# HGRN phase: deferred ScalarE post-processing of background projections, and moved weight-split and flush points

A Trainium2 kernel in Tile, reviewed for correctness before it was run.

## The reference

~~~python
import math
import jax, jax.numpy as jnp
from jax import lax
import numpy as np
D_MODEL = 1024
BATCH = 1
SEQ = 512
DEPTH = 2
N_MIXERS = 2
N_SSD_LAYERS = (DEPTH + 1) // 2
N_HGRN_LAYERS = DEPTH // 2
SSD_EXPAND = 2
SSD_D_INNER = SSD_EXPAND * D_MODEL
SSD_HEAD_DIM = 64
SSD_N_HEADS = SSD_D_INNER // SSD_HEAD_DIM
SSD_N_GROUPS = 4
SSD_HEADS_PER_GROUP = SSD_N_HEADS // SSD_N_GROUPS
SSD_D_STATE = 128
SSD_CONV_WIDTH = 4
SSD_CHUNK = 128
SSD_BC_DIM = SSD_N_GROUPS * SSD_D_STATE
SSD_CONV_DIM = SSD_D_INNER + 2 * SSD_BC_DIM
SSD_IN_DIM = SSD_D_INNER + SSD_CONV_DIM + SSD_N_HEADS
HGRN_EXPAND = 128
HGRN_N_HEADS = D_MODEL // HGRN_EXPAND
HGRN_HEAD_V = D_MODEL // HGRN_N_HEADS
HGRN_CHUNK = 64
HGRN_IN_DIM = 4 * D_MODEL
D_FF = 4 * D_MODEL
PLE_DIM = 256
DEEPNORM_ALPHA = (2.0 * DEPTH) ** 0.25
DEEPNORM_BETA = (8.0 * DEPTH) ** -0.25
LN_EPS = 1e-5
RMS_EPS = 1e-5
kernel_name = "hybrid_ssd_hgrn2_deepnorm_trunk"
def layer_norm(x, g, b):
    xf = x.astype(jnp.float32)
    mu = jnp.mean(xf, axis=-1, keepdims=True)
    xc = xf - mu
    var = jnp.mean(xc * xc, axis=-1, keepdims=True)
    y = xc * lax.rsqrt(var + LN_EPS) * g.astype(jnp.float32) + b.astype(jnp.float32)
    return y.astype(x.dtype)
def rms_norm(x, w):
    xf = x.astype(jnp.float32)
    return xf * lax.rsqrt(jnp.mean(xf * xf, axis=-1, keepdims=True) + RMS_EPS) * w.astype(jnp.float32)
def causal_depthwise_conv(u, w, b):
    k, c = w.shape
    out = lax.conv_general_dilated(u, w[:, None, :].astype(u.dtype), window_strides=(1,),
                                   padding=[(k - 1, 0)], dimension_numbers=('NWC', 'WIO', 'NWC'),
                                   feature_group_count=c)
    return out + b
def segsum_exp(a):
    t = a.shape[-1]
    cs = jnp.cumsum(a, axis=-1)
    seg = cs[..., :, None] - cs[..., None, :]
    mask = jnp.tril(jnp.ones((t, t), dtype=bool))
    return jnp.exp(jnp.where(mask, seg, -jnp.inf))
def ssd_mixer(u, w_in, conv_w, conv_b, dt_bias, a_log, d_skip, norm_w, w_out):
    bsz, seq, _ = u.shape
    nc = seq // SSD_CHUNK
    g_, r_, p_, n_ = SSD_N_GROUPS, SSD_HEADS_PER_GROUP, SSD_HEAD_DIM, SSD_D_STATE
    zxbcdt = u @ w_in
    z, xbc, dt = jnp.split(zxbcdt, [SSD_D_INNER, SSD_D_INNER + SSD_CONV_DIM], axis=-1)
    xbc = jax.nn.silu(causal_depthwise_conv(xbc, conv_w, conv_b))
    xs, bm, cm = jnp.split(xbc, [SSD_D_INNER, SSD_D_INNER + SSD_BC_DIM], axis=-1)
    xs = xs.astype(jnp.float32).reshape(bsz, nc, SSD_CHUNK, g_, r_, p_)
    bm = bm.astype(jnp.float32).reshape(bsz, nc, SSD_CHUNK, g_, n_)
    cm = cm.astype(jnp.float32).reshape(bsz, nc, SSD_CHUNK, g_, n_)
    dt = jax.nn.softplus(dt.astype(jnp.float32) + dt_bias.astype(jnp.float32))
    a = -jnp.exp(a_log.astype(jnp.float32))
    dt = dt.reshape(bsz, nc, SSD_CHUNK, g_, r_)
    da = dt * a.reshape(g_, r_)
    xdt = xs * dt[..., None]
    a_cs = jnp.cumsum(da, axis=2)
    decay = segsum_exp(jnp.moveaxis(da, 2, -1))
    cb = jnp.einsum('bclgn,bcsgn->bcgls', cm, bm)
    y_diag = jnp.einsum('bcgls,bcgrls,bcsgrp->bclgrp', cb, decay, xdt)
    decay_to_end = jnp.exp(a_cs[:, :, -1:] - a_cs)
    states = jnp.einsum('bclgn,bclgr,bclgrp->bcgrpn', bm, decay_to_end, xdt)
    chunk_decay = jnp.exp(a_cs[:, :, -1])
    def step(h, inp):
        st, dec = inp
        return h * dec[..., None, None] + st, h
    h0 = jnp.zeros((bsz, g_, r_, p_, n_), jnp.float32)
    _, prev = lax.scan(step, h0, (jnp.moveaxis(states, 1, 0), jnp.moveaxis(chunk_decay, 1, 0)))
    prev = jnp.moveaxis(prev, 0, 1)
    y_off = jnp.einsum('bclgn,bcgrpn,bclgr->bclgrp', cm, prev, jnp.exp(a_cs))
    y = y_diag + y_off + d_skip.astype(jnp.float32).reshape(g_, r_)[:, :, None] * xs
    y = y.reshape(bsz, seq, SSD_D_INNER) * jax.nn.silu(z.astype(jnp.float32))
    y = rms_norm(y.reshape(bsz, seq, g_, SSD_D_INNER // g_), norm_w.reshape(g_, SSD_D_INNER // g_))
    y = y.reshape(bsz, seq, SSD_D_INNER).astype(u.dtype)
    return y @ w_out
def hgrn2_mixer(u, w_in, lb, norm_w, w_out):
    bsz, seq, _ = u.shape
    nc = seq // HGRN_CHUNK
    h_, k_dim, v_dim, c_ = HGRN_N_HEADS, HGRN_EXPAND, HGRN_HEAD_V, HGRN_CHUNK
    q, fz, v, g = jnp.split(u @ w_in, 4, axis=-1)
    fz = fz.astype(jnp.float32)
    lb = lb.astype(jnp.float32)
    log_f = jnp.logaddexp(jnp.log(lb), jnp.log1p(-lb) + jax.nn.log_sigmoid(fz))
    k = (1.0 - lb) * jax.nn.sigmoid(-fz)
    def chunked(t, d):
        return jnp.moveaxis(t.astype(jnp.float32).reshape(bsz, nc, c_, h_, d), 1, 0)
    qc, kc, vc = chunked(q, k_dim), chunked(k, k_dim), chunked(v, v_dim)
    b_cs = jnp.cumsum(chunked(log_f, k_dim), axis=2)
    mask = jnp.tril(jnp.ones((c_, c_), dtype=bool))[None, :, :, None, None]
    def step(s_prev, inp):
        q_, kk, v_, b_ = inp
        diff = b_[:, :, None] - b_[:, None, :]
        dec = jnp.exp(jnp.where(mask, diff, -jnp.inf))
        scores = jnp.einsum('blhk,bshk,blshk->bhls', q_, kk, dec)
        o = jnp.einsum('bhls,bshv->blhv', scores, v_) + jnp.einsum('blhk,bhkv->blhv', q_ * jnp.exp(b_), s_prev)
        b_last = b_[:, -1]
        s_new = jnp.exp(b_last)[..., None] * s_prev + jnp.einsum(
            'bshk,bshv->bhkv', kk * jnp.exp(b_last[:, None] - b_), v_)
        return s_new, o
    s0 = jnp.zeros((bsz, h_, k_dim, v_dim), jnp.float32)
    _, o = lax.scan(step, s0, (qc, kc, vc, b_cs))
    o = jnp.moveaxis(o, 0, 1).reshape(bsz, seq, h_, v_dim)
    o = rms_norm(o, norm_w).reshape(bsz, seq, D_MODEL) * jax.nn.silu(g.astype(jnp.float32))
    return o.astype(u.dtype) @ w_out
def sq_relu_mlp(h, w1, w2):
    a = jax.nn.relu(h @ w1)
    return (a * a) @ w2
def setup_inputs(seed: int = 0) -> dict:
    key = jax.random.key(seed)
    ks = jax.random.split(key, 20)
    f32 = jnp.float32
    nrm = lambda k, shape, s: jax.random.normal(k, shape, f32) * s
    x = jax.random.normal(ks[0], (BATCH, SEQ, D_MODEL), f32)
    p = jax.random.normal(ks[1], (DEPTH, BATCH, SEQ, PLE_DIM), f32)
    ssd_w_in = nrm(ks[2], (N_SSD_LAYERS, D_MODEL, SSD_IN_DIM), D_MODEL ** -0.5)
    ssd_conv_w = nrm(ks[3], (N_SSD_LAYERS, SSD_CONV_WIDTH, SSD_CONV_DIM), SSD_CONV_WIDTH ** -0.5)
    ssd_conv_b = nrm(ks[4], (N_SSD_LAYERS, SSD_CONV_DIM), 0.02)
    dt0 = jnp.exp(jax.random.uniform(ks[5], (N_SSD_LAYERS, SSD_N_HEADS), f32,
                                     math.log(1e-3), math.log(1e-1)))
    ssd_dt_bias = dt0 + jnp.log(-jnp.expm1(-dt0))
    ssd_a_log = jnp.log(jax.random.uniform(ks[6], (N_SSD_LAYERS, SSD_N_HEADS), f32, 1.0, 16.0))
    ssd_d = 1.0 + nrm(ks[7], (N_SSD_LAYERS, SSD_N_HEADS), 0.02)
    ssd_norm_w = 1.0 + nrm(ks[8], (N_SSD_LAYERS, SSD_D_INNER), 0.02)
    ssd_w_out = nrm(ks[9], (N_SSD_LAYERS, SSD_D_INNER, D_MODEL), SSD_D_INNER ** -0.5 * DEEPNORM_BETA)
    hgrn_w_in = nrm(ks[10], (N_HGRN_LAYERS, D_MODEL, HGRN_IN_DIM), D_MODEL ** -0.5)
    hgrn_lower_bounds = nrm(ks[11], (N_HGRN_LAYERS, D_MODEL), 0.1)
    hgrn_norm_w = 1.0 + nrm(ks[12], (N_HGRN_LAYERS, HGRN_HEAD_V), 0.02)
    hgrn_w_out = nrm(ks[13], (N_HGRN_LAYERS, D_MODEL, D_MODEL), D_MODEL ** -0.5 * DEEPNORM_BETA)
    ln_g = 1.0 + nrm(ks[14], (DEPTH, 2, D_MODEL), 0.02)
    ln_b = nrm(ks[15], (DEPTH, 2, D_MODEL), 0.02)
    mlp_w1 = nrm(ks[16], (DEPTH, D_MODEL, D_FF), D_MODEL ** -0.5)
    mlp_w2 = nrm(ks[17], (DEPTH, D_FF, D_MODEL), D_FF ** -0.5 * DEEPNORM_BETA)
    ple_w_proj = nrm(ks[18], (DEPTH, PLE_DIM, D_MODEL), PLE_DIM ** -0.5)
    ple_w_gate = nrm(ks[19], (DEPTH, D_MODEL, D_MODEL), D_MODEL ** -0.5)
    return {"x": x, "p": p, "ssd_w_in": ssd_w_in, "ssd_conv_w": ssd_conv_w, "ssd_conv_b": ssd_conv_b,
            "ssd_dt_bias": ssd_dt_bias, "ssd_a_log": ssd_a_log, "ssd_d": ssd_d, "ssd_norm_w": ssd_norm_w,
            "ssd_w_out": ssd_w_out, "hgrn_w_in": hgrn_w_in, "hgrn_lower_bounds": hgrn_lower_bounds,
            "hgrn_norm_w": hgrn_norm_w, "hgrn_w_out": hgrn_w_out, "ln_g": ln_g, "ln_b": ln_b,
            "mlp_w1": mlp_w1, "mlp_w2": mlp_w2, "ple_w_proj": ple_w_proj, "ple_w_gate": ple_w_gate}
def reference(x, p, ssd_w_in, ssd_conv_w, ssd_conv_b, ssd_dt_bias, ssd_a_log, ssd_d, ssd_norm_w,
              ssd_w_out, hgrn_w_in, hgrn_lower_bounds, hgrn_norm_w, hgrn_w_out, ln_g, ln_b,
              mlp_w1, mlp_w2, ple_w_proj, ple_w_gate):
    lbs = jnp.cumsum(jax.nn.softmax(hgrn_lower_bounds.astype(jnp.float32), axis=0), axis=0)
    lbs = lbs - lbs[0:1]
    for i in range(DEPTH):
        j = i // N_MIXERS
        if i % N_MIXERS == 0:
            mix = ssd_mixer(x, ssd_w_in[j], ssd_conv_w[j], ssd_conv_b[j], ssd_dt_bias[j], ssd_a_log[j],
                            ssd_d[j], ssd_norm_w[j], ssd_w_out[j])
        else:
            mix = hgrn2_mixer(x, hgrn_w_in[j], lbs[j], hgrn_norm_w[j], hgrn_w_out[j])
        h = layer_norm(DEEPNORM_ALPHA * x + mix, ln_g[i, 0], ln_b[i, 0])
        h = layer_norm(DEEPNORM_ALPHA * h + sq_relu_mlp(h, mlp_w1[i], mlp_w2[i]), ln_g[i, 1], ln_b[i, 1])
        x = h + jax.nn.sigmoid(h @ ple_w_gate[i]) * (p[i] @ ple_w_proj[i])
    return x
_drawn_inputs = setup_inputs
def setup_inputs(seed=0):
    import zlib
    import numpy as np
    out = dict(_drawn_inputs(seed))
    spreads = {}
    factors = {'ssd_conv_b': 6.429, 'ssd_d': 8.0, 'ssd_norm_w': 8.0, 'hgrn_norm_w': 8.0}
    for name, (base, spread) in spreads.items():
        noise = np.random.default_rng([zlib.crc32(name.encode()), seed]).standard_normal(out[name].shape)
        drawn = base * np.exp(spread * noise) if base else spread * noise
        out[name] = __import__('jax').numpy.asarray(drawn.astype(out[name].dtype))
    for name, factor in factors.items():
        out[name] = (out[name] * factor).astype(out[name].dtype)
    return out
~~~

## The kernel before

This version passed the check below.

Parts that the change does not touch are left out, as marked.

~~~python
from contextlib import ExitStack
import numpy as np
import concourse.bass as bass
from concourse import mybir
from concourse._compat import with_exitstack
F32 = mybir.dt.float32
F32R = mybir.dt.float32r
U8 = mybir.dt.uint8
AF = mybir.ActivationFunctionType
ALU = mybir.AluOpType
PSUM = bass.MemoryType.PSUM
P = 128
T = 512
NCH = 4
D = 1024
DI = 2048
NG = 4
FF = 4096
PLE = 256
ALPHA = 4.0 ** 0.25
EPS = 1e-5
LEAD = 100
RAWS = 3
FIRST = 1000
SOON = 40
EARLY = 60
PERIODS = ("TTTTTTTT",) + 3 * ("TTQTQTQTQTQTQTQ",) + ("QQQQQQQ",)
SUMS = (60, 300, 300, 300)
JOBS = "q2 q3 v2 q4 q5 q6 q7 v3 o".split()
FILL = (2.94, 1.15, 1.35, 1.95, 2.22)
VALUE_SUMS = 60
STEPS = (2.0, 2.0, 1.4, 1.33)
AHEAD = 6.0
READY = 4
LAST = 0.78
CONSTS = dict(ident=P, triu=P, eps=1, convw=96, convb=24, dskip=16, snw=16, dtc=2, hlb=8, hnw=1)
@with_exitstack
def trunk(ctx: ExitStack, tc, a):
    nc = tc.nc
    pool = lambda name, bufs, **kw: ctx.enter_context(tc.tile_pool(name=name, bufs=bufs, **kw))
# ... lines 41 to 57 left out
    def mk(p, shape, tag, dt=F32, **kw):
        return p.tile(list(shape), dt, tag=tag, name=nm(tag), **kw)
    def f32(t):
        return t.bitcast(F32)
    two = dict(xs=2, sz=2, cv=2, cm=2, cbm=2)
    mlp = dict(r=8, blk=2, sg=2)
    bufs = dict(ssd=dict(two, ss=2), mlp0=mlp, hgrn=dict(two, xs=4, sz=4, cv=4, y=2, pv=2, btok=2, sc=2, scb=2, qd=2), mlp1=mlp)
    phase = []
    def begin(name):
# ... lines 67 to 69 left out
        phase.append(tc.tile_pool(name=name, bufs=1, reuse_waits="tile"))
        phase.append(phase[0].__enter__())
        phase.reverse()
        phase.append(bufs[name])
    def tmp(tag, shape, dt=F32):
        return mk(phase[0], shape, tag, dt, bufs=phase[2].get(tag, 1))
# ... lines 76 to 162 left out
    def layer_norm(i, c, gb, sums=None):
# ... lines 164 to 166 left out
        if sums is None:
# ... lines 168 to 170 left out
            nc.vector.bn_aggr(mv, st.rearrange("p a b -> p (a b)"))
            nc.scalar.activation(sd, mv[:, 1:2], AF.Sqrt, bias=eps)
        else:
            nc.vector.tensor_scalar(mv[:, 0:1], sums[:, c, 0:1], sums[:, c, 1:2], -1.0 / D, ALU.add, ALU.mult)
            sq = mk(sm, [P, 2], "lnsq")
            for h in range(2):
                nc.scalar.activation(
                    tmp("cbm" if i == 2 else "sg", [P, T]), src[:, h * 512 : (h + 1) * 512], AF.Square, bias=mv[:, 0:1], accum_out=sq[:, h : h + 1]
                )
            nc.vector.tensor_add(mv[:, 1:2], sq[:, 0:1], sq[:, 1:2])
            nc.scalar.activation(sd, mv[:, 1:2], AF.Sqrt, scale=1.0 / D, bias=eps)
        rs = mk(sm, [P, 1], "lnrs")
        nc.vector.reciprocal(rs, sd)
# ... lines 184 to 186 left out
    def transpose_split(src, dst, c):
        sl = slice(c * P, (c + 1) * P)
        for q in range(2):
# ... lines 190 to 198 left out
            yield
    def out_part(units, n, xs, c, h, first, scale, last=False, sums=None):
        sl = slice(c * P, (c + 1) * P)
        ps = bank(psj, "pj")
# ... lines 203 to 207 left out
        with tc.high_priority(offset=SOON if last else 0):
            if scale is not None:
                nc.vector.scalar_tensor_tensor(d, ps, scale[:, c : c + 1], d, ALU.mult, ALU.add)
            elif first:
                nc.vector.scalar_tensor_tensor(d, d, ALPHA, ps, ALU.mult, ALU.add)
            elif sums is not None:
                nc.vector.tensor_tensor_reduce(d, ps, d, 1.0, 0.0, ALU.add, ALU.add, sums[:, c, h : h + 1])
            else:
                nc.vector.tensor_add(d, ps, d)
    def out_project(w, xs, first, after=None, turned=None, sums=None, scale=None):
        if after is not None:
            units = [unit(w[i]) for i in range(4)]
            for c in range(NCH):
                for h in range(2):
                    out_part(units[2 * h : 2 * h + 2], 4, xs, c, h, first, scale, True, sums)
                after(c)
                for _ in turned(c):
                    pass
        else:
            for h in range(2):
                units = [unit(w[2 * h + i]) for i in range(2)]
                for c in range(NCH):
                    out_part(units, 4, xs, c, h, first, scale)
    def norm(i):
        gb = ln_params(i)
# ... lines 233 to 273 left out
    def block_product(w, blk, lead, first, after=None, turns=None, sums=None):
# ... lines 275 to 277 left out
        def product(x, f, name, start, i, j, turns=None):
# ... lines 279 to 282 left out
            for c in range(2):
                ps = banks[name][c]
                sl = slice(c * P, (c + 1) * P)
                for k in range(4):
# ... lines 287 to 290 left out
                    if turns and (c, k) in ((0, 3), (1, 1)):
                        next(turns)
                d = acc[:, 2 - 2 * i + c, j * 512 : (j + 1) * 512]
                with tc.high_priority(offset=SOON if after else 0):
# ... lines 295 to 317 left out
    def mlp_and_gate(layer, h_s, last):
        w1, w2 = a[f"w1_{layer}"], a[f"w2_{layer}"]
        blocks = {}
        def hidden(g):
# ... lines 322 to 326 left out
            for p in range(2):
                tiles = [4 * (2 * g + r) + 2 * p + i for r in range(2) for i in range(2)]
                us = []
                if g == p == 0:
                    for m in tiles:
                        us.append((unit(w1[m]), bank(psj, "pj")))
                        project(us[-1][0], h_s, us[-1][1], tok=slice(0, 256))
                zs = []
                for r in range(2):
                    z = mk(w4, [P, 2, T], "ab"[r])
                    for i in range(2):
# ... lines 338 to 344 left out
                        if i == 1:
                            nc.scalar.activation(z, z, AF.Square)
                            zs.append(z)
                            if r == 1:
                                half_blocks(blocks[g], *zs, p)
                        yield
        for g, period in enumerate(PERIODS):
            if g < 4:
                tiles = hidden(g)
            if g > 0:
# ... lines 355 to 362 left out
                w = [[[w2[8 * g - 8 + 4 * i + 2 * j + u] for u in range(2)] for j in range(2)] for i in range(2)]
                products = block_product(w, blocks.pop(g - 1), SUMS[g - 1], g == 1, *((after, turned(0), sums) if g == 4 else ()))
            for op in period:
                next(tiles if op == "T" else products)
        x_n = None if last else Split(8)
        rows = None if last else [tmp("blk", [P, 2, 4, 256]) for _ in range(2)]
# ... lines 369 to 386 left out
        for h in range(2):
            pu = unit(a[f"wp_{layer}"][h])
            gu = [unit(a[f"wg_{layer}"][4 * h + j]) for j in range(4)]
            for c in range(NCH):
                sl = slice(c * P, (c + 1) * P)
                if h == c == 0:
                    turns = turned(1)
                    for i in range(NCH):
                        proj(i, pu)
                        if i in (1, 2):
                            next(turns)
                end = last and h == 1 and c == NCH - 1
                if h == 1 and not end:
# ... lines 400 to 403 left out
                for k in range(8):
                    ks = slice((k % 2) * 512, (k % 2 + 1) * 512)
                    mm3(pg, h_s.h(k, sl), h_s.l(k, sl), gu[k // 2][0][:, ks], gu[k // 2][1][:, ks], k == 0, k == 7)
                    if turns and k in (2, 5):
                        next(turns)
                nc.scalar.activation(sg, pg, AF.Sigmoid)
                for i in range(2 if end else 1):
                    n = 256 if end else 512
                    cs = slice(i * n, (i + 1) * n)
                    if end:
                        proj(i, pu, c, cs)
                    pp = pps.pop(i if end else c)[:, cs]
                    nc.vector.tensor_mul(sg[:, cs], pp, sg[:, cs])
                    fs = slice(h * 512 + i * n, h * 512 + (i + 1) * n)
                    d = acc[:, c, fs]
                    nc.vector.tensor_add(d, sg[:, cs], d)
                    if last:
                        nc.sync.dma_start(a["out"][c * P : (c + 1) * P, fs], d)
                while late:
                    late.pop(0)()
                if not last:
                    late.append(lambda h=h, c=c: turn(h, c))
        return x_n, rows, late
    def values4(xs, rows, late):
        w = [[[a["whvg"][4 * j + 2 * i + u] for u in range(2)] for j in range(2)] for i in range(2)]
        t1, t2, t3, t4 = weight_sums(w, VALUE_SUMS, nc.vector)
        a11, a12, a21, a22 = (rows[i][:, j] for i in range(2) for j in range(2))
        res = [[mk(w4, [P, 2, T], "ab"[i]) for i in range(2)] for _ in range(2)]
        def put(f):
            t = mk(b8, [P, 2, 4, 256], "b8", F32R)
# ... lines 434 to 447 left out
        def first(i, j):
            return lambda c, ps: nc.scalar.copy(res[j][i][:, c], ps)
        def more(i, j):
            return lambda c, ps: nc.vector.tensor_add(res[j][i][:, c], ps, res[j][i][:, c])
        pair = lambda: [bank(psj, "pj") for _ in range(2)]
        sums = lambda t: [split(v) for v in t]
# ... lines 454 to 472 left out
        for j in range(2):
            for i in range(2):
                g = res[j][i][:, :, 256:]
                nc.scalar.activation(g, g, AF.Silu)
            made["vg", j] = res[j]
    ps = bank(psj, "pj")
    first = [bank(psy, "py0"), bank(psy, "py1"), bank(psj, "pj"), bank(psj, "pj")]
# ... lines 480 to 501 left out
    ab = row("xs")
    nc.scalar.activation(ab, pre, AF.Abs, bias=dtb)
    nc.scalar.activation(ab, ab, AF.Exp, scale=-1.0)
    vb = row("sz")
    nc.vector.tensor_scalar(vb, pre, dtb, 0.0, ALU.add, ALU.max)
    up = row("cv")
    nc.vector.tensor_scalar_add(up, ab, 1.0)
    r1 = row("cbm")
# ... lines 510 to 524 left out
    for c in range(NCH):
        nc.sync.dma_start(csd[:, c * P : (c + 1) * P], cs[32 * c : 32 * c + 32])
    wt = row("sz")
    nc.scalar.activation(wt, cs, AF.Exp, scale=-1.0, bias=cs[:, P - 1 : P])
    nc.vector.tensor_mul(wt, wt, dt)
    def dt_tail():
# ... lines 531 to 536 left out
    def conv_silu(ps, i, out):
        cv = tmp("cv", [P, T])
        nc.scalar.activation(cv, ps, AF.Identity, scale=convw[:, i, 3:4], bias=convb[:, i : i + 1])
        for k in range(3):
            d = 3 - k
            nc.vector.scalar_tensor_tensor(cv[:, d:], ps[:, : T - d], convw[:, i, k : k + 1], cv[:, d:], ALU.mult, ALU.add)
        nc.scalar.activation(out, cv, AF.Silu)
    wssd = a["wssd"]
    def projected(i):
# ... lines 546 to 550 left out
    def bc_group(g):
        bcm = []
        for which in range(2):
            ps = projected(10 * g + which)
            t = tmp(("bm", "cm")[which], [P, T])
            conv_silu(ps, 16 + 4 * which + g, t)
            bcm.append(t)
        return bcm
    def bc_prep(bcm):
# ... lines 560 to 575 left out
    def xz(j):
# ... lines 577 to 581 left out
        ps = projected(10 * (j // 4) + 3 + 2 * (j % 4))
        sz = tmp("sz", [P, T])
        nc.scalar.activation(sz, ps, AF.Silu)
        return xs, sz
    def core(j, xs, sz, y, toks, btok, cbm, cm, ss=None):
        dt_tok, w_tok, cs_tok = toks
        csb = mk(w4, [P, 2, T], "a")
# ... lines 589 to 645 left out
        nc.vector.tensor_add(y[:, P:], y[:, P:], ecs)
        nc.vector.tensor_mul(y, y, sz)
        return ri
    def sq_sum(y, ss):
# ... lines 650 to 655 left out
    def rms_group(ss):
# ... lines 657 to 662 left out
        ri = mk(sm, [P, NCH], "ri")
        nc.scalar.activation(ri, pr[:, : 64 * NCH].rearrange("p (c n) -> p c n", c=NCH)[:, :, 0], AF.Sqrt, bias=eps)
        nc.vector.reciprocal(ri, ri)
        return ri
    def ssd_out(g, s, ri, *after):
        out_project(a["wso"][4 * g : 4 * g + 4], s, False, *after, scale=ri)
    pend = None
    ys = None
    bcm = None
    prep = None
    outs = []
    for j in range(17):
        nbcm = bc_group(j // 4) if j % 4 == 0 and j < 16 else None
        cur = xz(j) if j < 16 else None
        if j == 4:
            nc.sync.dma_start(acc, a["x"])
            for c in range(NCH):
                nc.vector.tensor_scalar(acc[:, c, :], acc[:, c, :], ALPHA, None, ALU.mult)
        if pend is not None:
            i = j - 1
            if i % 4 == 0:
                ys = Split(4)
                ss = None
                prep = bc_prep(bcm)
            y = tmp("y", [P, T])
            due = bool(outs) and (i % 4 == 1 or i == 15) and i != 13
            ri = core(i, *pend, y, toks, *prep, outs[0][2] if due else None)
            w = snw[:, i : i + 1]
            nc.scalar.activation(ys.h(i % 4), y, AF.Copy, scale=w)
            nc.vector.scalar_tensor_tensor(ys.l(i % 4), y, w, f32(ys.h(i % 4)), ALU.mult, ALU.subtract)
            ss = sq_sum(y, ss)
            if i % 4 == 3:
                outs.append((i // 4, ys, ss))
            if due:
                ssd_out(*outs.pop(0)[:2], ri)
        if nbcm is not None:
            bcm = nbcm
        pend = cur
    h_s, *after = norm(0)
    g, s, ss = outs.pop(0)
    ssd_out(g, s, rms_group(ss), *after)
    begin("mlp0")
    x_s, rows, late = mlp_and_gate(0, h_s, False)
    made = {}
    with tc.manual_schedule(engines={mybir.EngineType.PE}):
        values4(x_s, rows, late)
    begin("hgrn")
    lmask = mk(cpool, [P, 8, 32], "lmask", U8)
    lmf = mk(raws, [P, 1024], "raw")[:, :256].rearrange("p (m l) -> p m l", m=8)
    nc.sync.dma_start(lmf, a["lmask"])
    nc.vector.tensor_copy(lmask, lmf)
    scs = [tmp("sc", [P, NCH, P]) for _ in range(2)]
    scbs = [tmp("scb", [P, NCH, 32]) for _ in range(2)]
    for t in scs + scbs:
        nc.gpsimd.memset(t, 0.0)
    lb0 = mk(cpool, [P, 8], "lb0")
    nc.vector.tensor_sub(lb0, hlb, hlb)
    nc.scalar.activation(lb0, lb0, AF.Exp)
    lbr = mk(cpool, [P, 8], "lbr")
    nc.vector.reciprocal(lbr, lb0)
    nc.vector.tensor_mul(lb0, lb0, lbr)
    lb = mk(cpool, [P, 8], "lb")
    nc.vector.tensor_sub(lb, lb0, lb0)
    lbc = mk(cpool, [P, 8], "lbc")
    nc.vector.tensor_scalar(lbc, lb, -1.0, 1.0, ALU.mult, ALU.add)
    sources = []
    raised, ready = [], []
    def lift():
        if sources:
            raw = mk(raws, [P, 1024], "raw")
            with tc.high_priority(offset=LEAD):
                nc.sync.dma_start(raw, sources.pop(0))
            raised.append(raw)
    def feed(n=1):
        while n and raised and len(ready) < READY:
            ready.append(split(raised.pop(0), 0))
            lift()
            n -= 1
    def take():
        if not ready:
            feed()
        return ready.pop(0)
    def vg(i):
        pss = {}
        units = []
        res = [mk(w4, [P, 2, T], "ab"[half]) for half in range(2)]
        for j, c in ((j, c) for j in range(4) for c in range(NCH)):
            if j == len(units):
                units.append(take())
            if j == 0:
                pss[c] = bank(psj, "pj")
            hi, lo = units[j]
            sl = slice(c * P, (c + 1) * P)
            for k in range(2):
                ks = slice(k * 512, (k + 1) * 512)
                x = x_s.h(2 * j + k, sl), x_s.l(2 * j + k, sl)
                mm3(pss[c], *x, hi[:, ks], lo[:, ks], j + k == 0, j == 3 and k == 1)
                yield 0.65
            if j == 3:
                nc.scalar.copy(res[c // 2][:, c % 2], pss[c])
        for r in res:
            nc.scalar.activation(r[:, :, 256:], r[:, :, 256:], AF.Silu)
        made["vg", i] = res
    def qf(h):
        ps = []
        for w in range(2):
            hi, lo = take()
            ps.append(bank(psj, "pj"))
            for k in range(8):
                c = slice(k * P, (k + 1) * P)
                mm3(ps[w], hi[:, c], lo[:, c], x_s.h(k), x_s.l(k), k == 0, k == 7)
                yield 0.65
            if w == 0:
                q = tmp("xs", [P, T])
                nc.scalar.copy(q, ps[0])
        f = tmp("sz", [P, T])
        nc.scalar.activation(f, ps[1], AF.Sigmoid)
        nc.scalar.activation(f, f, AF.Identity, scale=lbc[:, h : h + 1], bias=lb[:, h : h + 1])
        kk = tmp("cv", [P, T])
        nc.scalar.activation(kk, ps[1], AF.Sigmoid, scale=-1.0)
        nc.scalar.activation(kk, kk, AF.Copy, scale=lbc[:, h : h + 1])
        made["qf", h] = q, f, kk
    def out0():
        for h in range(2):
            units = [take() for i in range(2)]
            for c in range(NCH):
                sl = slice(c * P, (c + 1) * P)
                ps = bank(psj, "pj")
                for k in range(4):
                    hi, lo = units[k // 2]
                    ks = slice((k % 2) * 512, (k % 2 + 1) * 512)
                    mm3(ps, halves[0].h(k, sl), halves[0].l(k, sl), hi[:, ks], lo[:, ks], k == 0, k == 3)
                    yield 0.65
                d = acc[:, c, h * 512 : (h + 1) * 512]
                nc.vector.scalar_tensor_tensor(d, d, ALPHA, ps, ALU.mult, ALU.add)
    for job in ["q0", "q1"] + JOBS:
        name, n = {"v": ("whvg", 4), "q": ("whq", 2), "o": ("who", 4)}[job[0]]
        sources += [a[name][n * int(job[1:] or 0) + j] for j in range(n)]
    def background():
        yield from qf(0)
        yield from qf(1)
        for job in JOBS:
            yield from {"v": vg, "q": qf}[job[0]](int(job[1])) if job != "o" else out0()
    bg = background()
    credit = [0.0]
    def need(*key):
        while key not in made:
            next(bg)
        return made[key]
    def fill(n):
        credit[0] += n
        while credit[0] > 0:
            n = next(bg, None)
            if n is None:
                return
            credit[0] -= n
    def blocks32(t):
        return t.rearrange("p (b u) -> p b u", u=32)
    def distant(near, qd, tot, u):
        sv = qd.rearrange("p k (s f u) -> p k s f u", f=4, u=u)
        tv = tot.rearrange("p (k s f) -> p k s f", k=T // 32, f=4)
        v2 = near[:, :, 64:80].rearrange("p k (s t u) -> p k s t u", t=2, u=u)
        v3 = near[:, :, 80:].rearrange("p k (s u) -> p k s u", u=u)
        for t in range(2):
            nc.vector.tensor_mul(v2[:, :, :, t], sv[:, :, :, 2 + t], bc(tv[:, :, :, 1 + t], 3, u))
        nc.vector.tensor_mul(v3, v2[:, :, :, 1], bc(tv[:, :, :, 1], 3, u))
    def enter_heads(h0):
        R = range(2)
        q, f, kk = ([need("qf", h0 + r)[n] for r in R] for n in range(3))
        near = [tmp("qd", [P, T // 32, 88]) for r in R]
        qd = [t[:, :, 32:64] for t in near]
        for r in R:
            nc.vector.tensor_mul(qd[r], blocks32(q[r]), blocks32(f[r]))
            distant(near[r], qd[r], f[r], 1)
        for r in R:
            nc.scalar.copy(near[r][:, :, :32], blocks32(q[r]))
        made["core", h0] = q, f, kk, near, qd
    def hcore(h0, s, i0):
        R = range(2)
        q, f, kk, near, qd = made.pop(("core", h0))
        py = lambda r: bank(psy, "py%d" % r)
        tokens = lambda c, b: (slice(b, b + 32), slice(c * P + b, c * P + b + 32))
        tot = f
        tots = [tmp("y", [P, T]) for r in R]
        toff = 0
        wide = {0: 0, 2: 32}
        keep = lambda to, mask, pc: nc.vector.copy_predicated(to, bc(mask, 1, NCH), pc)
        byblock = lambda t: t.rearrange("p (c b u) -> p c b u", c=NCH, u=32)
        for m in range(5):
            half = 1 << m
            if m in wide:
                pcs = [py(r) for r in R]
            for r in R:
                if m not in wide and m < 4:
                    continue
                n = 88 - wide[m] if m in wide else 16
                for c in range(NCH):
                    for b in range(0, P, 32):
                        bs, ts = tokens(c, b)
                        if m in wide:
                            at, qs = n * c, near[r][:, ts.start // 32, wide[m] :]
                        else:
                            at, qs = 224 + n * c, qd[r][:, ts.start + 16 : ts.stop]
                        nc.tensor.matmul(pcs[r][bs, at : at + n], kk[r][:, ts], qs, start=True, stop=True)
            nb = T // (2 * half)
            nt = []
            for r in R:
                kv = kk[r].rearrange("p (b two u) -> p b two u", two=2, u=half)
                tv = tot[r].rearrange("p (b two) -> p b two", two=2)
                nc.vector.tensor_mul(kv[:, :, 0, :], kv[:, :, 0, :], bc(tv[:, :, 1], 2, half))
                if m < 4:
                    old = qd[r].rearrange("p k (s two u) -> p k s two u", two=2, u=half)
                    new = old if m < 3 else q[r].rearrange("p (k s two u) -> p k s two u", k=T // 32, two=2, u=half)
                    ta = tot[r].rearrange("p (k s two) -> p k s two", k=T // 32, two=2)[:, :, :, 0]
                    nc.vector.tensor_mul(new[:, :, :, 1], old[:, :, :, 1], bc(ta, 3, half))
                    if m == 3:
                        nc.scalar.copy(new[:, :, :, 0], old[:, :, :, 0])
                        qd[r] = q[r]
                else:
                    qv = qd[r].rearrange("p (b two u) -> p b two u", two=2, u=half)
                    nc.vector.tensor_mul(qv[:, :, 1, :], qv[:, :, 1, :], bc(tv[:, :, 0], 2, half))
                nt.append(tots[r][:, toff : toff + nb])
                nc.vector.tensor_mul(nt[r], tv[:, :, 0], tv[:, :, 1])
            toff += nb
            tot = nt
            if m == 4:
                far = [t.rearrange("p k l -> p (k l)")[:, : 96 * NCH].rearrange("p (c d u) -> p c d u", c=NCH, u=32) for t in near]
                for r in R:
                    qv, tv = byblock(qd[r]), tot[r].rearrange("p (c b) -> p c b", c=NCH)
                    nc.vector.tensor_mul(far[r][:, :, :2], qv[:, :, 2:], bc(tv[:, :, 1:3], 3, 32))
                    nc.vector.tensor_mul(far[r][:, :, 2], far[r][:, :, 1], bc(tv[:, :, 1], 2, 32))
            if m == 1:
                for r in R:
                    distant(near[r], qd[r], tot[r], 4)
            for r in R if m not in wide else ():
                sc, scb, pc = scs[r], scbs[r], pcs[r]
                if m < 4:
                    w = m - 1
                    n = 88 - wide[w]
                    u = 1 << w
                    pc = pc[:, : n * NCH].rearrange("p (c l) -> p c l", c=NCH)
                    if w == 0:
                        keep(scb, lmask[:, 0], pc[:, :, :32])
                    pc = pc[:, :, 32 - wide[w] :]
                    m0 = 1 + 3 * (w // 2)
                    keep(scb, lmask[:, m0], pc[:, :, :32])
                    sv = scb.rearrange("p c (s f u) -> p c s f u", f=4, u=u)
                    mv = lmask.rearrange("p m (s f u) -> p m s f u", f=4, u=u)
                    v2 = pc[:, :, 32:48].rearrange("p c (s t u) -> p c s t u", t=2, u=u)
                    for t in range(2):
                        keep(sv[:, :, :, 2 + t], mv[:, m0 + 1, :, 2 + t], v2[:, :, :, t])
                    keep(sv[:, :, :, 3], mv[:, m0 + 2, :, 3], pc[:, :, 48:].rearrange("p c (s u) -> p c s u", u=u))
                elif m == 4:
                    pc = pc[:, 224:288].rearrange("p (c l) -> p c l", c=NCH)
                    keep(scb[:, :, 16:], lmask[:, 7, 16:], pc)
                    for b in range(0, P, 32):
                        bs = slice(b, b + 32)
                        nc.scalar.copy(sc[bs, :, bs], scb[bs])
            if m not in wide:
                feed()
                yield FILL[0] * STEPS[m // 2]
        row = lambda k, odd: 32 * (3 - k if odd else k)
        first = lambda k: 288 + 128 * (k == 2)
        runs = [[(0, 0), (0, 2)], [(1, 0), (1, 2), (2, 1), (2, 3)], [(2, 0), (2, 2), (1, 1), (1, 3)], [(0, 1), (0, 3)]]
        runs = [[(k, c, b) for k, c in run for b in range(k + 1, 4)] for run in runs]
        for r in R:
            qv = byblock(qd[r])
            for group in zip(*runs):
                for k, c, b in group:
                    g, at, s0 = row(k, c % 2), first(k) + 32 * ((3 - k) * (c // 2) + b - k - 1), c * P + 32 * k
                    qs = qv[:, c, b] if b == k + 1 else far[r][:, c, 2 if k == 0 and b == 3 else b - 2]
                    nc.tensor.matmul(pcs[r][g : g + 32, at : at + 32], kk[r][:, s0 : s0 + 32], qs, start=True, stop=True)
        nt = []
        for r in R:
            kv, tv = byblock(kk[r]), tot[r].rearrange("p (c b) -> p c b", c=NCH)
            wv = tots[r][:, toff : toff + 2 * NCH].rearrange("p (c b) -> p c b", c=NCH)
            nt.append(tots[r][:, toff + 2 * NCH : toff + 3 * NCH])
            nc.vector.tensor_mul(wv[:, :, 1], tv[:, :, 2], tv[:, :, 3])
            nc.vector.tensor_mul(wv[:, :, 0], tv[:, :, 1], wv[:, :, 1])
            nc.vector.tensor_mul(kv[:, :, :2], kv[:, :, :2], bc(wv, 3, 32))
            nc.vector.tensor_mul(kv[:, :, 2], kv[:, :, 2], bc(tv[:, :, 3], 2, 32))
            nc.vector.tensor_mul(nt[r], tv[:, :, 0], wv[:, :, 0])
        heads = [t.rearrange("p (c b) -> p c b", c=NCH)[:, :, 0] for t in tot]
        tot = nt
        def settle(r):
            qv = byblock(qd[r])
            nc.vector.tensor_mul(qv[:, :, 1], qv[:, :, 1], bc(heads[r], 2, 32))
            nc.vector.tensor_mul(qv[:, :, 2:], far[r][:, :, 0::2], bc(bc(heads[r], 2, 2), 3, 32))
            for k in range(3):
                for odd in range(2):
                    g, n = row(k, odd), 96 - 32 * k
                    pc = pcs[r][g : g + 32, first(k) : first(k) + 2 * n].rearrange("p (c l) -> p c l", c=2)
                    nc.scalar.copy(scs[r][32 * k : 32 * k + 32, odd::2, 32 * (k + 1) :], pc)
        yield FILL[0] * STEPS[3]
        kt = []
        for r in R:
            pt = bank(pst, "pt")
            for c in range(3):
                nc.tensor.transpose(pt[:, c * P : (c + 1) * P], kk[r][:, c * P : (c + 1) * P], ident)
            kt.append(tmp("btok", [P, 3, P]))
            nc.scalar.copy(kt[r], pt[:, : 3 * P].rearrange("p (c k) -> p c k", c=3))
            settle(1 - r)
            if r:
                feed()
            yield FILL[1]
        res = need("vg", h0 // 2)
        v = lambda c, r: res[c // 2][:, c % 2, r * P : (r + 1) * P]
        sg = lambda c, r: res[c // 2][:, c % 2, 256 + r * P : 256 + (r + 1) * P]
        sv = []
        for r in R:
            pss = py(1) if r else bank(psm, "pm")
            for c in range(3):
                nc.tensor.matmul(pss[:, c * P : (c + 1) * P], kt[r][:, c, :], v(c, r), start=True, stop=True)
            sv.append(tmp("pv", [P, 3, P]))
            nc.scalar.copy(sv[r][:, 0], pss[:, 0:P])
            for c in range(1, 3):
                nc.vector.scalar_tensor_tensor(
                    sv[r][:, c], sv[r][:, c - 1], tot[r][:, c : c + 1], pss[:, c * P : (c + 1) * P], ALU.mult, ALU.add
                )
            yield FILL[2]
        if h0 < 6:
            enter_heads(h0 + 2)
        feed()
        os = []
        for r in R:
            po = py(r)
            for c in range(NCH):
                sl = slice(c * P, (c + 1) * P)
                nc.tensor.matmul(po[:, sl], scs[r][:, c, :], v(c, r), start=True, stop=c == 0)
                if c:
                    nc.tensor.matmul(po[:, sl], qd[r][:, sl], sv[r][:, c - 1, :], start=False, stop=True)
            ms = mk(sm, [P, NCH], "hms")
            o = tmp("cbm", [P, NCH, P])
            for c in range(NCH):
                nc.scalar.activation(o[:, c, :], po[:, c * P : (c + 1) * P], AF.Square, accum_out=ms[:, c : c + 1])
            nc.scalar.activation(ms, ms, AF.Sqrt, scale=1.0 / P, bias=eps)
            ri = mk(sm, [P, NCH], "hri")
            nc.vector.reciprocal(ri, ms)
            for c in range(NCH):
                nc.vector.scalar_tensor_tensor(
                    o[:, c, :], po[:, c * P : (c + 1) * P], ri[:, c : c + 1], sg(c, r), ALU.mult, ALU.mult
                )
            os.append(o)
            yield FILL[3]
        for r in R:
            pt = bank(pst, "pt")
            for c in range(NCH):
                nc.tensor.transpose(pt[:, c * P : (c + 1) * P], os[r][:, c, :], ident)
            nc.scalar.activation(s.h(i0 + r), pt, AF.Copy, scale=hnw[:, 0:1])
            nc.vector.scalar_tensor_tensor(s.l(i0 + r), pt, hnw[:, 0:1], f32(s.h(i0 + r)), ALU.mult, ALU.subtract)
            feed()
            yield FILL[4]
    halves = []
    with tc.manual_schedule(engines={mybir.EngineType.PE, mybir.EngineType.Activation, mybir.EngineType.DVE}):
        for _ in range(RAWS):
            lift()
        feed(3)
        for h in range(0, 8, 2):
            if h % 4 == 0:
                halves.append(Split(4))
            if h == 0:
                enter_heads(0)
                fill(AHEAD)
            scale = 1.0 if h < 6 else LAST
            for n in hcore(h, halves[-1], h % 4):
                fill(n * scale)
        for _ in bg:
            pass
    h_s, *after = norm(2)
    out_project(a["who"][4:8], halves[1], False, *after)
    begin("mlp1")
    mlp_and_gate(1, h_s, True)
    phase[1].__exit__(None, None, None)
def _levels():
    i = np.arange(P)
    out = np.zeros((P, 8, 32), np.float32)
    s, l = i[:, None] % 32, i[None, :32]
    out[:, 0, :] = s == l
    for n, u in ((1, 1), (4, 4)):
        for d in range(3):
            out[:, n + d, :] = (s // u == l // u - d - 1) & (s // (4 * u) == l // (4 * u))
    out[:, 7, :] = (s < 16) & (l >= 16)
    return out
def _tiles_m(w):
    k, m = w.shape
    return np.ascontiguousarray(w.reshape(k // P, P, m // P, P).transpose(2, 1, 0, 3)).reshape(m // P, P, k)
def _tiles_g(w):
    k = w.shape[0]
    v = w.reshape(k // 512, 2, 2, P, 2, 512).transpose(0, 4, 1, 3, 2, 5)
    return np.ascontiguousarray(v).reshape(k // 128, P, D)
def _tiles_h(w):
    k = w.shape[0]
    v = w.reshape(k // 256, 2, P, 2, 512).transpose(3, 0, 2, 1, 4)
    return np.ascontiguousarray(v).reshape(k // 128, P, D)
def _tiles_vg(wv, wg):
    v = np.stack([wv, wg]).reshape(2, 4, 2, P, 4, 256).transpose(4, 1, 3, 2, 0, 5)
    return np.ascontiguousarray(v).reshape(16, P, 1024)
def _cols(v):
    return np.ascontiguousarray(v.reshape(-1, P).T)
def _rows(v):
    return np.ascontiguousarray(v.reshape(-1, P, v.shape[1]).transpose(1, 0, 2))
def kernel(**inputs):
    import concourse.bacc as _bacc
    import concourse.tile as _tile
    from concourse.bass_utils import run_bass_kernel_spmd as _run
    g = {k: np.asarray(v) for k, v in inputs.items()}
    f = np.float32
    x = g["x"][0]
    w = g["ssd_w_in"][0]
    wz, wx, wbc, wdt = w[:, :DI], w[:, DI : 2 * DI], w[:, 2 * DI : 2 * DI + D], w[:, 2 * DI + D :]
    tz, tx, tbc = _tiles_m(wz), _tiles_m(wx), _tiles_m(wbc)
    order = []
    for i in range(4):
        order += [tbc[i], tbc[4 + i]]
        for j in range(4 * i, 4 * i + 4):
            order += [tx[j], tz[j]]
    early = np.stack([t.reshape(P, 8, P) for t in order[:4]], axis=2).reshape(P, 8, T)
    wh = g["hgrn_w_in"][0]
    hq, hf, hv, hg = (wh[:, i * D : (i + 1) * D] for i in range(4))
    tq, tf = _tiles_m(hq), _tiles_m(hf)
    cw = g["ssd_conv_w"][0]
    dtc = np.tile(np.stack([g["ssd_dt_bias"][0], g["ssd_a_log"][0]], axis=1), (4, 1))
    consts = {
        "ident": np.eye(P, dtype=f),
        "triu": np.triu(np.ones((P, P), f)),
        "eps": np.full((P, 1), EPS, f),
        "convw": np.ascontiguousarray(cw.T.reshape(24, P, 4).transpose(1, 0, 2)).reshape(P, 96),
        "convb": _cols(g["ssd_conv_b"][0]),
        "dskip": _cols(np.repeat(g["ssd_d"][0], 64)),
        "snw": _cols(g["ssd_norm_w"][0]),
        "dtc": dtc,
        "hlb": _cols(g["hgrn_lower_bounds"][0]),
        "hnw": g["hgrn_norm_w"][0].reshape(P, 1),
    }
    lng, lnb = g["ln_g"].reshape(4, D), g["ln_b"].reshape(4, D)
    arrays = {
        "x": np.ascontiguousarray(x.reshape(NCH, P, D).transpose(1, 0, 2)),
        "xw": np.ascontiguousarray(np.stack([_rows(x.T), early], axis=2).transpose(1, 0, 2, 3)),
        "wdt": np.ascontiguousarray(wdt.reshape(8, P, 32).transpose(1, 0, 2)).reshape(P, 256),
        "wssd": np.stack(order[4:]),
# ... lines 1103 to 1118 left out
    for name, v in arrays.items():
        v = np.ascontiguousarray(v)
        feeds[f"in_{name}"] = v
        args[name] = nc.dram_tensor(f"in_{name}", v.shape, mybir.dt.from_np(v.dtype), kind="ExternalInput").ap()
    args["csd"] = nc.dram_tensor("csd", (32, T), F32).ap()
    args["out"] = nc.dram_tensor("out_0", (T, D), F32, kind="ExternalOutput").ap()
# ... lines 1125 to 1129 left out
~~~

## The change

In the HGRN phase, PE, ScalarE and VectorE run in program order, so the closing activations of each background projection (the sigmoids of `qf`, the SiLU of `vg`) can stall ScalarE right behind a matmul that has only just been issued. The change wraps these activations in `finish` closures held in a list `due`. `flush()` emits them at chosen points: inside the head core, in the next projection, or when `need` asks for the result. One `feed()` also moves from the key-transpose loop to just before the preceding yield, so that the weight split is emitted earlier.

~~~diff
--- before.py
+++ after.py
@@ -732,8 +732,12 @@
             raw = mk(raws, [P, 1024], "raw")
             with tc.high_priority(offset=LEAD):
                 nc.sync.dma_start(raw, sources.pop(0))
             raised.append(raw)
+    due = []
+    def flush():
+        while due:
+            due.pop(0)()
     def feed(n=1):
         while n and raised and len(ready) < READY:
             ready.append(split(raised.pop(0), 0))
             lift()
@@ -749,8 +753,10 @@
         for j, c in ((j, c) for j in range(4) for c in range(NCH)):
             if j == len(units):
                 units.append(take())
             if j == 0:
+                if c == 2:
+                    flush()
                 pss[c] = bank(psj, "pj")
             hi, lo = units[j]
             sl = slice(c * P, (c + 1) * P)
             for k in range(2):
@@ -759,11 +765,13 @@
                 mm3(pss[c], *x, hi[:, ks], lo[:, ks], j + k == 0, j == 3 and k == 1)
                 yield 0.65
             if j == 3:
                 nc.scalar.copy(res[c // 2][:, c % 2], pss[c])
-        for r in res:
-            nc.scalar.activation(r[:, :, 256:], r[:, :, 256:], AF.Silu)
-        made["vg", i] = res
+        def finish():
+            for r in res:
+                nc.scalar.activation(r[:, :, 256:], r[:, :, 256:], AF.Silu)
+            made["vg", i] = res
+        due.append(finish)
     def qf(h):
         ps = []
         for w in range(2):
             hi, lo = take()
@@ -772,18 +780,22 @@
                 c = slice(k * P, (k + 1) * P)
                 mm3(ps[w], hi[:, c], lo[:, c], x_s.h(k), x_s.l(k), k == 0, k == 7)
                 yield 0.65
             if w == 0:
+                flush()
                 q = tmp("xs", [P, T])
                 nc.scalar.copy(q, ps[0])
-        f = tmp("sz", [P, T])
-        nc.scalar.activation(f, ps[1], AF.Sigmoid)
-        nc.scalar.activation(f, f, AF.Identity, scale=lbc[:, h : h + 1], bias=lb[:, h : h + 1])
-        kk = tmp("cv", [P, T])
-        nc.scalar.activation(kk, ps[1], AF.Sigmoid, scale=-1.0)
-        nc.scalar.activation(kk, kk, AF.Copy, scale=lbc[:, h : h + 1])
-        made["qf", h] = q, f, kk
+        def finish():
+            f = tmp("sz", [P, T])
+            nc.scalar.activation(f, ps[1], AF.Sigmoid)
+            nc.scalar.activation(f, f, AF.Identity, scale=lbc[:, h : h + 1], bias=lb[:, h : h + 1])
+            kk = tmp("cv", [P, T])
+            nc.scalar.activation(kk, ps[1], AF.Sigmoid, scale=-1.0)
+            nc.scalar.activation(kk, kk, AF.Copy, scale=lbc[:, h : h + 1])
+            made["qf", h] = q, f, kk
+        due.append(finish)
     def out0():
+        flush()
         for h in range(2):
             units = [take() for i in range(2)]
             for c in range(NCH):
                 sl = slice(c * P, (c + 1) * P)
@@ -806,9 +818,12 @@
     bg = background()
     credit = [0.0]
     def need(*key):
         while key not in made:
-            next(bg)
+            if due:
+                flush()
+            else:
+                next(bg)
         return made[key]
     def fill(n):
         credit[0] += n
         while credit[0] > 0:
@@ -918,8 +933,9 @@
                     for b in range(0, P, 32):
                         bs = slice(b, b + 32)
                         nc.scalar.copy(sc[bs, :, bs], scb[bs])
             if m not in wide:
+                flush()
                 feed()
                 yield FILL[0] * STEPS[m // 2]
         row = lambda k, odd: 32 * (3 - k if odd else k)
         first = lambda k: 288 + 128 * (k == 2)
@@ -952,8 +968,9 @@
                 for odd in range(2):
                     g, n = row(k, odd), 96 - 32 * k
                     pc = pcs[r][g : g + 32, first(k) : first(k) + 2 * n].rearrange("p (c l) -> p c l", c=2)
                     nc.scalar.copy(scs[r][32 * k : 32 * k + 32, odd::2, 32 * (k + 1) :], pc)
+        feed()
         yield FILL[0] * STEPS[3]
         kt = []
         for r in R:
             pt = bank(pst, "pt")
@@ -961,10 +978,8 @@
                 nc.tensor.transpose(pt[:, c * P : (c + 1) * P], kk[r][:, c * P : (c + 1) * P], ident)
             kt.append(tmp("btok", [P, 3, P]))
             nc.scalar.copy(kt[r], pt[:, : 3 * P].rearrange("p (c k) -> p c k", c=3))
             settle(1 - r)
-            if r:
-                feed()
             yield FILL[1]
         res = need("vg", h0 // 2)
         v = lambda c, r: res[c // 2][:, c % 2, r * P : (r + 1) * P]
         sg = lambda c, r: res[c // 2][:, c % 2, 256 + r * P : 256 + (r + 1) * P]
@@ -1009,8 +1024,10 @@
             for c in range(NCH):
                 nc.tensor.transpose(pt[:, c * P : (c + 1) * P], os[r][:, c, :], ident)
             nc.scalar.activation(s.h(i0 + r), pt, AF.Copy, scale=hnw[:, 0:1])
             nc.vector.scalar_tensor_tensor(s.l(i0 + r), pt, hnw[:, 0:1], f32(s.h(i0 + r)), ALU.mult, ALU.subtract)
+            if r:
+                flush()
             feed()
             yield FILL[4]
     halves = []
     with tc.manual_schedule(engines={mybir.EngineType.PE, mybir.EngineType.Activation, mybir.EngineType.DVE}):
@@ -1027,8 +1044,9 @@
             for n in hcore(h, halves[-1], h % 4):
                 fill(n * scale)
         for _ in bg:
             pass
+        flush()
     h_s, *after = norm(2)
     out_project(a["who"][4:8], halves[1], False, *after)
     begin("mlp1")
     mlp_and_gate(1, h_s, True)
~~~

## The check

The check is the build for the chip, then a run in the instruction-level simulator with its race detector on. The run must end, and the outputs must be finite and agree with the reference within bounds. The ways it can end:

A. it passes
B. a data race: two accesses to the same memory (SBUF, PSUM or DRAM) that nothing orders, a PSUM bank conflict among them
C. a semaphore race: a wait that different increments can meet, or an increment or clear that is not ordered with a wait and can change what the wait sees
D. deadlock or hang: instructions wait on each other for ever, whether the build finds the cycle, the simulator stops, or the run times out
E. NaN or inf turns up in an output or on the way
F. wrong values: finite, but they differ from the reference by more than the check allows
G. a read of memory that was never written or still holds another tile's data, or an access out of bounds
H. the build refuses the kernel: no space, an operand or instruction that the hardware rules do not allow, or a check of the builder such as low-precision accumulation
I. the chip stops the program with an error

## The review, before the run

The arithmetic is unchanged; only emission order moves. With `manual_schedule` on PE, Activation and DVE, the main danger is a slot or PSUM bank whose release is emitted after the write that needs it. The second is a consumer that gets a tile before its producer is emitted.

**Where the background stands.** `fill` advances by 0.65 per yield, and the yield counts are unchanged (16 per `qf`, 32 per `vg` and `out0`). After `enter_heads(0)` the generator is one yield into q2. Job ends on that scale are q2 16, q3 32, v2 64, q4 80, q5 96, q6 112, q7 128, v3 160, o 192. One `hcore` adds about 33.1 of credit, or 51 yields. Positions at the end of `hcore(0)`, `hcore(2)` and `hcore(4)` are 62, 113 and 164.

**PSUM `pj`, the place of least trust.** `vg` accumulates in four banks at once, so at least four exist. A deferred `qf` now keeps `ps[1]` open into the next job.
- q then q: old `ps[1]` plus new `ps[0]` are open. The flush at `if w == 0` comes before the second bank is requested, so two are live.
- q3 then v2: old `ps[1]`, `pss[0]` and `pss[1]` make three. `if c == 2: flush()` emits the sigmoids before `pss[2]` and `pss[3]` are written, so the fourth bank's release is emitted first.
- q7 then v3: three yields into v3 the `m == 4` flush has already emitted q7's finish.
- v then q or o: `nc.scalar.copy(res[c // 2][:, c % 2], pss[c])` is not deferred. Only the SBUF SiLU waits.

The Trainium skill's "PSUM — Partial Sum Buffer" forbids two engines in one bank and quadrant together. The pending tile keeps its own bank until its two sigmoid reads, so that holds.

**SBUF `xs`, `sz`, `cv` (4 slots each).** `q` is written at the same yield as before.
- q4's copy comes at yield 73, during `hcore(2)`, after every use of q0.
- q6's copy comes at yield 105, in the fill after both `os` iterations of `hcore(2)`, so all reads of q2 are already emitted.
- `f` and `kk` are now written later, which only relaxes their waits. f4/kk4 are emitted near yield 89, f5/kk5 by `need` in `enter_heads(4)`, f6/kk6 at `m == 1` of `hcore(4)`, and f7/kk7 at its `m == 4`. The old heads' cores are complete each time.

**Consumers.** Tiles are reached only through `made`, which `finish` fills. `need` flushes before it advances `bg`, so it cannot exhaust the generator with the key still pending. v2's SiLU is emitted in `hcore(2)` at `m == 3`, before `hcore(4)` needs it. v3's is emitted by `out0`'s opening `flush()` at yield 161, before `hcore(6)`. Nothing is left at the end, and a final `flush()` covers that.

**Weight splits.** There are seven `feed()` calls per core before and after. `ready` peaks at 4, at the end of `hcore(4)`. The new feed point raises it to 1, 3 and 3 in the first three cores, with one unit in use, so live splits do not exceed the earlier peak. If `ready` is empty at yield 49, `take()` feeds itself. All 28 units are consumed, and `lift` and `feed` do nothing once the lists run out. Each `raw` slot is refilled only after its split is emitted.

**Closures and names.** `ps`, `q`, `h`, `res` and `i` belong to one generator call, so late binding is harmless. `due` reuses the name of the SSD loop's flag, but that loop is over by then. `finish` never appends to `due`, so `flush` terminates.

**Other items.** The value tiles in `w4` are first written by undeferred copies at the same yields as before. `py0`, `py1`, `pt` and `pm` are untouched. No shape, dtype or operand changes, and no uninitialised read is added.

The remaining doubt is the pool sizes in the omitted lines, but no pool's demand rises past what is visible here.

Chances: A 0.92, B 0.01, C 0.01, D 0.03, E 0.003, F 0.012, G 0.005, H 0.008, I 0.002.

Forecast: A.

## The result

The version passed the check.

## An earlier try

An earlier version of this change deadlocked:

~~~text
DeadlockException: Deadlock detected!
Tile pj_1207_7267 (needed by I-7268, InstMatmult from kernel.py::98) is waiting for a slot of tag 'pj' of pool 'psj' (bufs=4); all of that tag's slots are held by pj_1195_7097, pj_1201_7182, pj_1202_7189, pj_1206_7260.
Tile raw_1218_7346 (needed by I-7347, InstDMACopy from kernel.py::734) is waiting for a slot of tag 'raw' of pool 'raws' (bufs=3); all of that tag's slots are held by raw_1193_7081, raw_1198_7169, raw_1205_7255.
If the tiles on a line above must be live at the same time, raise bufs= for their tag or give some of them another tag.
  line 1140, in kernel: with _tile.TileContext(nc) as tc:
~~~

From that version to this one:

~~~diff
--- before.py
+++ after.py
@@ -748,56 +748,59 @@
         return ready.pop(0)
     def vg(i):
         pss = {}
         units = []
         res = [mk(w4, [P, 2, T], "ab"[half]) for half in range(2)]
         for j, c in ((j, c) for j in range(4) for c in range(NCH)):
             if j == len(units):
                 units.append(take())
             if j == 0:
+                if c == 2:
+                    flush()
                 pss[c] = bank(psj, "pj")
             hi, lo = units[j]
             sl = slice(c * P, (c + 1) * P)
             for k in range(2):
                 ks = slice(k * 512, (k + 1) * 512)
                 x = x_s.h(2 * j + k, sl), x_s.l(2 * j + k, sl)
                 mm3(pss[c], *x, hi[:, ks], lo[:, ks], j + k == 0, j == 3 and k == 1)
                 yield 0.65
             if j == 3:
                 nc.scalar.copy(res[c // 2][:, c % 2], pss[c])
         def finish():
             for r in res:
                 nc.scalar.activation(r[:, :, 256:], r[:, :, 256:], AF.Silu)
             made["vg", i] = res
         due.append(finish)
     def qf(h):
-        flush()
         ps = []
         for w in range(2):
             hi, lo = take()
             ps.append(bank(psj, "pj"))
             for k in range(8):
                 c = slice(k * P, (k + 1) * P)
                 mm3(ps[w], hi[:, c], lo[:, c], x_s.h(k), x_s.l(k), k == 0, k == 7)
                 yield 0.65
             if w == 0:
+                flush()
                 q = tmp("xs", [P, T])
                 nc.scalar.copy(q, ps[0])
         def finish():
             f = tmp("sz", [P, T])
             nc.scalar.activation(f, ps[1], AF.Sigmoid)
             nc.scalar.activation(f, f, AF.Identity, scale=lbc[:, h : h + 1], bias=lb[:, h : h + 1])
             kk = tmp("cv", [P, T])
             nc.scalar.activation(kk, ps[1], AF.Sigmoid, scale=-1.0)
             nc.scalar.activation(kk, kk, AF.Copy, scale=lbc[:, h : h + 1])
             made["qf", h] = q, f, kk
         due.append(finish)
     def out0():
+        flush()
         for h in range(2):
             units = [take() for i in range(2)]
             for c in range(NCH):
                 sl = slice(c * P, (c + 1) * P)
                 ps = bank(psj, "pj")
                 for k in range(4):
                     hi, lo = units[k // 2]
                     ks = slice((k % 2) * 512, (k % 2 + 1) * 512)
                     mm3(ps, halves[0].h(k, sl), halves[0].l(k, sl), hi[:, ks], lo[:, ks], k == 0, k == 3)
~~~

## Which parts matter

Each of these was run through the same check:

- the change without its part at lines 753 to 765 (from `pss[c] = bank(psj, "pj")`) of the kernel before: deadlocked ("DeadlockException: Deadlock detected! / Tile pj_1207_7267 (needed by I-7268, InstMatmult from kernel.py::98) is waiting for a slot of tag 'pj' of pool 'psj' (bufs=4); all of that tag's slots are held by pj_1195_7097, pj_1201_7182, pj_1202_7189, pj_1206_7260. / Tile raw_1218_7346 (needed by I-7347, InstDMACopy from kernel.py::734) is waiting for a slot of tag 'raw' of pool 'raws' (bufs=3); all of that tag's slots are held by raw_1193_7081, raw_1198_7169, raw_1205_7255.")
- the change without its part at lines 776 to 810 (from `q = tmp("xs", [P, T])`) of the kernel before: passed the check

## Why

**Where it could have hung.** Under `manual_schedule`, PE, Activation and DVE run in emission order. Deferring the end of `qf` leaves `ps[1]` in a `pj` slot until the two sigmoids of `finish` have run. `vg` then opens four accumulators of its own, and the deadlock report gives the pool as `bufs=4`. A pending `ps[1]` plus four accumulators makes five.

**The trip, counted out.** Count background yields from the start of q2: q3 ends at 32 and v2 covers 33 to 64. `enter_heads(0)` leaves the generator at 1, and the fill of `AHEAD` brings it to 11. In `hcore(0)` the fills after `m == 1`, `m == 3` and `m == 4` end at 20, 29 and 35. The `m == 4` flush comes at 29, before q3's `finish` is appended at yield 33. The next fill, `FILL[0] * STEPS[3]`, runs to 41 and covers the first matmuls of `pss[2]` (yield 37) and `pss[3]` (yield 39). `hcore` itself has no `flush()` between those points.

**The earlier try.** In emission order:
- The waiter comes first: PE's first matmul into `pss[3]`.
- Then PE emits the transposes of `kk`, and ScalarE emits the copy `nc.scalar.copy(kt[r], ...)` that reads them.
- Only later, when `enter_heads(2)` asks `need` for head 3, come the sigmoids that free q3's `ps[1]`.

PE waits for the slot, and the sigmoids that free it stand behind the `kt` copy on ScalarE. That copy waits for transposes that stand behind the stuck matmul on PE. The report names four held `pj` tiles and one that waits. The holders fit q3's `ps[1]` and `pss[0]` to `pss[2]`, and the waiter fits `pss[3]`. `raw_1205` falls between `pj_1202` and `pj_1206`, which fits the `feed()` emitted between yields 35 and 36.

**What closes it.** In `vg`, `if c == 2: flush()` emits the pending sigmoids at yield 37, ahead of the first write to `pss[2]`. Three tiles are then open and `pss[2]` takes the fourth slot. `pss[3]` waits only for sigmoids that already precede the `kt` copy. The run without the part at lines 753 to 765 restores the undeferred SiLU and drops this flush. It deadlocks with the same report, so deferring the SiLU is not the cause.

The run without the part at lines 776 to 810 takes out the `qf` deferral, the flushes in `qf` and `out0`, and the change to `need`. It passes, which fits: no `qf` bank is then held open.

**q7 then v3.** Three yields of v3 are out when `hcore(4)` reaches its `m == 4` flush, which releases q7's bank before `pss[2]`. By this count the flush inside `vg` is not needed there. No run isolates that.

**Two `qf` in a row.** `flush()` under `if w == 0` runs before the second bank is requested, so at most the old `ps[1]` and the new `ps[0]` are open.

**SBUF slots.** `sz` and `cv` have four slots each, first written at flush time. f4 is emitted at yield 89, inside `hcore(2)`, when every use of head 0 is already out. f6 and f7 come inside `hcore(4)`, after `hcore(2)` has ended at 113.

**Values.** Consumers go through `made`, which only `finish` fills for these jobs. `need` flushes before it advances `bg`. The arithmetic is the same in both versions.

**Not settled.** A flush at `c == 3` would also precede the fifth tile, but it was not run. The earlier try also lacked the flush in `out0` and had the `qf` flush at the start; the run without lines 753 to 765 kept both of the newer places and still deadlocked, so they do not cure it alone, and no run shows whether either is needed. The `raw` line of the report is probably a consequence, since `feed` splits the oldest raw before the next `lift`; the lines of `split` are left out.

## On a chip

The pass says nothing of whether the move saves time: grouping the sigmoids and SiLUs differently among the copies, squares and square roots may change how often ScalarE switches table sets, which the Trainium skill's "ScalarE: Activation LUTs" puts at about 2.66 µs a switch. The same page says the functions are spline approximations, so their exact error on a chip is also open; no chip run is shown.

## The review in hindsight

The forecast of A was right. The deciding step was the bank count: "q3 then v2: old `ps[1]`, `pss[0]` and `pss[1]` make three. `if c == 2: flush()` emits the sigmoids before `pss[2]` and `pss[3]` are written". That is the pair of jobs the deadlock of the earlier try points to, and the line whose removal with its part brings the deadlock back. The review inferred at least four banks from `vg` alone, and the report confirms `bufs=4`.

Its yield positions (62, 113 and 164) hold up on recounting, as does the remark that the `m == 4` flush has emitted q7's `finish` three yields into v3.

One gap remains. The review counted open banks but did not write out what a missing flush would do on ScalarE, namely that the `kt` copy emitted before the sigmoids waits for transposes behind the stuck matmul. That step turns a full pool into a cycle, and it also shows why the flush in `need` comes too late at this point; the `m == 4` flush in `hcore` comes too early, before q3's `finish` is in `due`.

## What to carry to other kernels

When the work that releases a PSUM bank is deferred under a manual schedule, count the deferred tile together with every bank the next job opens, for each pair of adjacent jobs. The release must be emitted before any instruction on its own engine that depends on work behind the waiting matmul. A flush at the start of some jobs may not be enough if another kind of job takes the whole pool. Count the yields to see which flush really comes first.
